# A change to a kernel

A Trainium2 kernel in raw Bass. Each change is traced through the code before it is run; then its result is given, and at the end why.

## The inputs

From the reference program:

~~~python
D_MODEL = 1024
BATCH = 1
SEQ = 512
DEPTH = 1
MEM_LEN = 256
CONV_CH = D_MODEL
CONV_K = 31
DIFF_HEADS = D_MODEL // 128
DIFF_HEAD_DIM = 64
DIFF_V_DIM = 2 * DIFF_HEAD_DIM
DIFF_WIDTH = DIFF_HEADS * DIFF_V_DIM
X_HEADS = 4
X_HEAD_DIM = D_MODEL // X_HEADS
X_WIDTH = X_HEADS * X_HEAD_DIM
N_BRANCH = 3
Q_BLOCK = 128
IN_SIZES = (
    2 * CONV_CH,
    CONV_CH,
    DIFF_WIDTH,
    DIFF_WIDTH,
    DIFF_WIDTH,
    DIFF_WIDTH,
    X_WIDTH,
    X_WIDTH,
    N_BRANCH * D_MODEL,
)
IN_COLS = sum(IN_SIZES)
IN_SPLITS = tuple(int(c) for c in np.cumsum(IN_SIZES)[:-1])
MIX_A = D_MODEL // 2
MIX_B = D_MODEL - MIX_A
CHUNK = 128
A_GROUPS = 4
A_GROUP_DIM = MIX_A // A_GROUPS
B_HEAD_DIM = 64
B_HEADS = MIX_B // B_HEAD_DIM
LORA_W = 64
LORA_A = 64
LORA_G = 160
RWKV_COLS = 3 * MIX_B + LORA_W + LORA_A + LORA_G
IN_COLS_2 = 2 * MIX_A + RWKV_COLS
FFN_HIDDEN = ((8 * D_MODEL + 3 * 256 - 1) // (3 * 256)) * 256
ALPHA = (2 * DEPTH) ** 0.25
LN_EPS = 1e-5
def setup_inputs(seed=0):
    out = dict(first_inputs(seed))
    for name, value in second_inputs(seed + 1).items():
        if name != "x":
            out[name + "_2"] = value
    return out
def setup_inputs(seed=0):
    import zlib
    import numpy as np
    out = dict(_drawn_inputs(seed))
    spreads = {}
    factors = {'mem_norm_g': 8.0,
     'conv_dw_b': 7.106,
     'conv_ln_g': 5.176,
     'conv_ln_b': 31.511,
     'diff_qn_g': 4.538,
     'diff_kn_g': 4.833,
     'lambda_q1': 3.237,
     'lambda_q2': 200.0,
     'diff_subln_g': 4.407,
     'x_qn_g': 8.0,
     'x_kn_g': 8.0,
     'emb_ln_b_2': 2.793,
     'b_ada_2': 4.839,
     'sg_ln_g_2': 29.589,
     'sg_ln_b_2': 64.0,
     'b_s_2': 7.138,
     'w_up_2': 8.0,
     'a0_2': 8.0,
     'a_up_2': 3.065,
     'k_k_2': 182.474,
     'k_a_2': 8.0,
     'r_k_2': 3.428,
     'lnx_g_2': 28.423,
     'lnx_b_2': 64.0,
     'ln1_b_2': 2.82,
     'ln2_b_2': 2.905}
    for name, (base, spread) in spreads.items():
        noise = np.random.default_rng([zlib.crc32(name.encode()), seed]).standard_normal(out[name].shape)
        drawn = base * np.exp(spread * noise) if base else spread * noise
        out[name] = __import__('jax').numpy.asarray(drawn.astype(out[name].dtype))
    for name, factor in factors.items():
        out[name] = (out[name] * factor).astype(out[name].dtype)
    return out
~~~

## The kernel

This version passes the check below. Parts that the changes do not touch are left out, as marked.

~~~python
import itertools
import math
import numpy as np
import concourse.bass as bass
from concourse import mybir
FP32 = mybir.dt.float32
FP32R = mybir.dt.float32r
ACT = mybir.ActivationFunctionType
ALU = mybir.AluOpType
AX = mybir.AxisListType.X
P = 128
D = 1024
S = 512
M = 256
KT = D // P
TT = S // P
MT = M // P
# ... lines 18 to 21 left out
X_HEADS = 4
X_DIM = D // X_HEADS
# ... lines 24 to 33 left out
LOG2_SHIFT = 20
LN_EXP = "natural_log_exp_and_others"
RAW, SPLIT = 4, 3
LEAD = {1: 5, 2: 6}
# ... lines 38 to 43 stand in the diff
COLUMN_VECTORS = [
    ("norm_g", D), ("mem_norm_g", D), ("conv_dw_b", D), ("conv_ln_g", D), ("conv_ln_b", D),
    ("diff_qn_g", HALF), ("diff_kn_g", HALF), ("diff_subln_g", P), ("x_qn_g", X_DIM), ("x_kn_g", X_DIM),
    ("emb_ln_g_2", D), ("emb_ln_b_2", D), ("mu_shift_2", 1824), ("w0_2", MIX), ("a0_2", MIX),
# ... lines 48 to 56 left out
W_IN_AT = {"conv_a": 0, "conv_b": 1024, "conv_gate": 2048, "dq": 3072, "dk": 4096, "dv": 5120,
           "d_gate": 6144, "xq": 7168, "x_gate": 8192, "merge": 9216}
GATE_OF = {0: 0, 1: 2, 2: 1}
def unit_plan():
    plan = []
    ada = [(("ada", v, k), "w_ada_2", "A", 0, v * D + k * P) for v in range(6) for k in range(KT)]
    def f(label, array, column):
        plan.append((label, array, "F", 0, column))
    def t(label, array, column):
        for pair in range(KT // 2):
            plan.append(((*label, pair), array, "T", 256 * pair, column))
# ... lines 68 to 70 left out
    def project(branch, w):
        for d in range(KT + LEAD[branch]):
            if d >= LEAD[branch]:
                f(("proj", branch, d - LEAD[branch]), w, (d - LEAD[branch]) * P)
                a()
            if d < KT:
                f(("merge", branch, d), "w_in", W_IN_AT["merge"] + GATE_OF[branch] * D + d * P)
                a()
    for n in range(KT):
# ... lines 80 to 93 stand in the diff
        if h == 0:
            for name, n in (("x_gate", 0), ("xq", 0), ("xq", 1), ("x_gate", 1)):
                f((name, n), "w_in", W_IN_AT[name] + n * P)
        for c in range(2) if h else ():
# ... lines 98 to 102 left out
        if h == 0:
            for d in range(KT):
                f(("proj", 0, d), "w_conv_proj", d * P)
                a()
    project(1, "w_x_proj")
    for h in range(HEADS):
# ... lines 109 to 111 left out
        if h in DV_AT:
            t(("dv", DV_AT[h]), "w_in", W_IN_AT["dv"] + DV_AT[h] * 512)
# ... lines 114 to 117 left out
    for half in range(2):
        t(("w_out", half), "w_out", half * 512)
    for n in range(4):
        f(("pu", n), "w_in_2", n * P)
    t(("pv", 0), "w_in_2", MIX)
    for n in SHIFT_ORDER:
        f(("rwkv", n), "w_in_2", 2 * MIX + n * P)
    for half in range(2):
        t(("w_out_2", half), "w_out_2", half * 512)
    for n in range(FT):
        f(("ffn_g", n), "w_ffn_in_2", n * P)
        f(("ffn_u", n), "w_ffn_in_2", FFN + n * P)
    for n in range(FT):
# ... lines 131 to 140 stand in the diff
    def up(self, *key):
        self.count += self.step
        if self.counting:
            assert key not in self.value, key
            self.value[key] = self.count
        assert self.value[key] == self.count, key
        return self.sem, self.step
    def at(self, *key):
        return self.sem, self.value.get(key, 1) if self.counting else self.value[key]
# ... lines 150 to 154 left out
    def up(self):
        self.count += 1
        return self.sem, 1
    def last(self):
        return self.sem, self.count
# ... lines 160 to 164 left out
    def take(self, engine, signal, *key):
        if self.free is not None:
            engine.wait_ge(*self.free[0].at(*self.free[1]))
        self.free = (signal, key)
        return self.ap
# ... lines 170 to 172 left out
    def take(self, engine, use, signal, *key):
        place = self.places[self.uses % len(self.places)]
        self.uses += 1
        assert self.of.get(use, place.ap) is place.ap, use
        self.of[use] = place.ap
        return place.take(engine, signal, *key)
# ... lines 179 to 189 left out
        self.nc, self.at, self.end = nc, at, end
# ... lines 191 to 199 left out
def view(t):
    return t.bitcast(FP32)
# ... lines 202 to 207 left out
def build(nc, dram, out):
# ... lines 209 to 214 left out
    def signal(name, step=1):
        signals.append(Signal(nc.alloc_semaphore(name), step))
        return signals[-1]
# ... lines 218 to 223 left out
    usable = Map(nc, (nc.sbuf_base + 31) // 32 * 32, nc.sbuf_usable_end)
    raw = [usable(f"raw{n}", [P, UNIT]) for n in range(RAW)]
    parts = [usable.pair(f"weight{n}", [P, UNIT]) for n in range(SPLIT)]
    scratch = [usable(f"scratch{n}", [P, S]) for n in range(8)]
    ident = usable("ident", [P, P])
    ones_all = usable("ones_all", [P, P])
# ... lines 230 to 236 stand in the diff
    x_gain = usable("x_gain", [P, 2])
    lam = usable("lam", [P, 8])
    Y_AT = usable.at
# ... lines 240 to 244 left out
    y_T = here("y_T", [P, KT, S])
    here = Map(nc, H_AT, B_AT)
    h_T = here.pair("h_T", [P, KT, S])
# ... lines 248 to 261 left out
    mem_T = here.pair("mem_T", [P, KT, M])
    kx_at = here.at
    k_x = here.pair("k_x", [P, KT, M])
# ... lines 265 to 346 left out
    bank_places = [Place(bank[:, :]) for bank in banks]
    def bank_ring(numbers):
        rings.append(Ring([bank_places[n] for n in numbers]))
# ... lines 350 to 356 stand in the diff
    half_places, last_places = bank_ring((0, 1, 2, 3)), bank_ring((3, 4, 5, 6, 7, 0, 1, 2))
    places = [Place(t[:, :]) for t in (*scratch, *more)]
    def place_ring(numbers, extra=()):
# ... lines 360 to 362 left out
    norm_ring, norm_ring_q = place_ring((8, 9, 0, 1)), place_ring((8, 9))
# ... lines 364 to 373 left out
    def column(name, n=0):
        at = COLUMN_AT[name] + n
        return columns[:, at:at + 1]
    def vector_columns(name, n=KT):
        return columns[:, COLUMN_AT[name]:COLUMN_AT[name] + n]
# ... lines 379 to 385 stand in the diff
    EPS6, EPS5, EPSG, SHIFT = eps[:, 0:1], eps[:, 1:2], eps[:, 2:3], eps[:, 3:4]
    class Mix:
        def __init__(self, part):
            self.part = part
# ... lines 390 to 397 stand in the diff
        return slice(n * size, (n + 1) * size)
    def grid(ap, c=P):
        return ap.rearrange("p (n c) -> p n c", c=c)
# ... lines 401 to 408 left out
    act_own = chain("act_own")
# ... lines 410 to 414 left out
    product = signal("product")
    taken = {"act": signal("taken_act"), "dve": signal("taken_dve")}
    x_loaded = [signal(f"x{t}_loaded", 16) for t in range(TT)]
    mem_loaded = [signal(f"mem{t}_loaded", 16) for t in range(MT)]
# ... lines 419 to 426 left out
    turned, turned_hi, turned_lo = signal("turned"), signal("turned_hi"), signal("turned_lo")
    conv_tapped, conv_done = signal("conv_tapped"), signal("conv_done")
    conv_mean, conv_centred = signal("conv_mean"), signal("conv_centred")
    conv_sq, conv_summed, conv_r = signal("conv_sq"), signal("conv_summed"), signal("conv_r")
    conv_normed, conv_silu, conv_gated = signal("conv_normed"), signal("conv_silu"), signal("conv_gated")
    branch_hi, branch_lo = signal("branch_hi"), signal("branch_lo")
# ... lines 433 to 438 stand in the diff
    p_turned, p_hi, p_lo = signal("p_turned"), signal("p_hi"), signal("p_lo")
    value, o_sq, o_sum = signal("o_value"), signal("o_sq"), signal("o_sum")
    o_r, o_normed, o_gated = signal("o_r"), signal("o_normed"), signal("o_gated")
# ... lines 442 to 465 left out
    def activate(act, o, i, func, bias=0.0, scale=1.0, accum=None):
        if func in (ACT.Exp, ACT.Ln) and table[0] != LN_EXP:
            act.preload_act_table_set(LN_EXP)
            table[0] = LN_EXP
        elif func not in (ACT.Exp, ACT.Ln, ACT.Copy, ACT.Square, ACT.Identity):
            table[0] = func
        if accum is None:
            return act.activation(o, i, func, bias=bias, scale=scale)
        return act.activation(o, i, func, bias=bias, scale=scale, accum_out=accum)
# ... lines 475 to 482 left out
    def feed_hi(act, count=1):
        for _ in range(count):
            n = progress["hi"]
            if n == len(weights_of):
                return
            progress["hi"] += 1
            u = weights_of[n]
            act.wait_ge(*(weight_scaled.at(u) if plan[u][0][0] == "ffn_out" else raw_loaded[u % RAW].at(u)))
            if n >= SPLIT:
                act.wait_ge(*given_back(weights_of[n - SPLIT]))
            act.activation(parts[n % SPLIT][0][:, :], raw[u % RAW][:, :], ACT.Copy).then_inc(*weight_hi.up(u))
    def lo_ready(u):
        return weight_lo_pool.at(u) if u in by_pool else weight_lo.at(u)
    def split_lo(engine, u, ready):
        hi, lo = parts[turn_of[u] % SPLIT]
        engine.wait_ge(*weight_hi.at(u))
        engine.tensor_tensor(lo[:, :], raw[u % RAW][:, :], view(hi[:, :]), ALU.subtract).then_inc(*ready.up(u))
# ... lines 500 to 520 left out
        for half in range(2):
# ... lines 522 to 539 left out
    def pool_program(pool):
        pool.memset(ident[:, :], 0.0).then_inc(*pool_own.up())
        pool.memset(ones_all[:, :], 1.0).then_inc(*pool_own.up())
        pool.memset(ones_head[:, :], 0.0).then_inc(*pool_own.up())
        pool.memset(EPS6, 1e-6).then_inc(*pool_own.up())
# ... lines 545 to 587 left out
        for half in range(2):
# ... lines 589 to 642 left out
    def feature_unit(pe, label, bank, rhs, width=S, mid=None, ready=None):
        u = index[label]
        hi, lo = parts[turn_of[u] % SPLIT]
        pe.wait_ge(*lo_ready(u))
        for k in range(KT):
            if ready:
                pe.wait_ge(*ready(k))
            done = mm3(pe, bank[:, 0:width], (hi[:, cut(k)], lo[:, cut(k)]), (rhs[0][:, k, 0:width], rhs[1][:, k, 0:width]),
                       k == 0, k == KT - 1)
            if k == KT // 2 - 1 and mid:
                mid()
        done.then_inc(*product.up(*label))
    def token_unit(pe, label, pair, out_banks, lhs, bank_of):
        for _ in token_steps(pe, label, pair, out_banks, lhs, bank_of):
            pass
    def token_steps(pe, label, pair, out_banks, lhs, bank_of):
        u = index[(*label, pair)]
        hi, lo = parts[turn_of[u] % SPLIT]
        tiles, last = TILES[label[0]], pair == KT // 2 - 1
        pe.wait_ge(*lo_ready(u))
        for t in range(tiles):
# ... lines 664 to 669 left out
            if last:
                done.then_inc(*product.up(*label, "tile", t))
            elif t == tiles - 1:
                done.then_inc(*product.up(*label, pair))
            yield
    def token_rows(pe, label, out_banks, lhs, turn):
        last = KT // 2 - 1
        for t in range(TT):
            for pair in range(1, last + 1):
# ... lines 679 to 685 left out
                if pair == last:
                    done.then_inc(*product.up(*label, "tile", t))
                elif t == TT - 1:
                    done.then_inc(*product.up(*label, pair))
            if t == 2:
                turn()
    def unit_bank(pe, label):
        return units.take(pe, label, taken[TAKEN_BY[label[0]]], *label)
# ... lines 694 to 701 left out
    def pe_turn_pair(pe, what, tiles, g, pair):
        for k in (2 * pair, 2 * pair + 1):
# ... lines 704 to 710 left out
            done.then_inc(*turned.up(what, g, k))
    def pe_turn_group(pe, what, tiles, g):
        for pair in range(KT // 2):
            pe_turn_pair(pe, what, tiles, g, pair)
    def pe_program(pe):
# ... lines 716 to 718 left out
        for n in range(KT - 1):
# ... lines 720 to 725 left out
            feature_unit(pe, ("merge", 0, n), unit_bank(pe, ("merge", 0, n)), h_T,
                         mid=(lambda: pe_conv_mean(pe, n - 1)) if n else None)
# ... lines 728 to 736 left out
    def pe_conv_mean(pe, n):
        bank = stats.take(pe, "mean", conv_normed, KT - 1) if n == 0 else stats["mean"]
        pe.wait_ge(*conv_done.at(n))
        done = pe.matmul(bank, ones_all[:, :], conv[:, n, :], start=n == 0, stop=n == KT - 1)
        if n == KT - 1:
            done.then_inc(*conv_mean.up())
    def pe_conv_squares(pe, n):
# ... lines 744 to 785 stand in the diff
            pe.wait_ge(*norm_lo.at("xq", h, 1))
        for c in range(2):
            done = mm3(pe, bank[:, 0:M], (q_x[h % 2][0][:, c, cut(t)], q_x[h % 2][1][:, c, cut(t)]),
                       (k_x[0][:, 2 * h + c, :], k_x[1][:, 2 * h + c, :]), c == 0, c == 1)
        done.then_inc(*score.up("x", h, t))
    def pe_cross_turn(pe, h, t):
        bank = side.take(pe, ("xt", h, t), p_lo, "x", h, t)
        pe.wait_ge(*mixed.at("x", h, t))
        for j in range(MT):
            done = pe.transpose(bank[:, cut(j)], p_ring["x", h, t][:, cut(j)], ident[:, :])
        done.then_inc(*p_turned.up("x", h, t))
    def pe_cross_value(pe, h, c):
        bank = side.take(pe, ("xo", h, c), o_gated, "x", h, c)
# ... lines 799 to 801 left out
        for j in range(MT):
            done = mm3(pe, bank, (v_x[0][:, j, cols], v_x[1][:, j, cols]), (p_T[0][:, j, :], p_T[1][:, j, :]), j == 0,
                       j == MT - 1)
        done.then_inc(*value.up("x", h, c))
    def pe_cross(pe):
# ... lines 807 to 812 left out
        def query_sum():
            bank = stats.take(pe, ("xq", h), norm_r, "xq", h)
            for c in range(2):
                pe.wait_ge(*norm_sq.at("xq", h, c))
                done = pe.matmul(bank, ones_all[:, :], norm_ring_q["xq", h, c], start=c == 0, stop=c == 1)
            done.then_inc(*norm_sum.up("xq", h))
        def second_value():
            pe_cross_value(pe, h - 1, 1)
        for h in range(X_HEADS):
            if h == 1:
# ... lines 823 to 825 left out
                pe.wait_ge(*norm_lo.at("xk", X_HEADS - 1, 1))
                pe.wait_ge(*v_lo.at("x", 1, MT - 1))
# ... lines 828 to 841 left out
            feature_unit(pe, ("x_gate", 2 * h + 1), unit_bank(pe, ("x_gate", 2 * h + 1)), h_T,
                         mid=second_value if later else query_sum)
# ... lines 844 to 861 left out
    def pe_diff_scores(pe, h, t):
        n = (t + 1) * P
        if t == 0:
            pe.wait_ge(*norm_lo.at("dq", h))
            pe.wait_ge(*norm_lo.at("dk", h))
# ... lines 867 to 871 left out
        bank = side.take(pe, ("dt", h, t), p_lo, "d", h, t)
# ... lines 873 to 877 left out
        bank = side.take(pe, ("do", h), o_normed, h)
# ... lines 879 to 885 left out
    def pe_diff_sum(pe, h):
        bank = stats.take(pe, ("do", h), o_r, h)
        pe.wait_ge(*o_sq.at(h))
        pe.matmul(bank, ones_all[:, :], o_ring[h], start=True, stop=True).then_inc(*o_sum.up(h))
    def pe_qk_sum(pe, what, h):
        bank = stats.take(pe, (what, h), norm_r, what, h)
        pe.wait_ge(*norm_sq.at(what, h))
        pe.matmul(bank, ones_head[:, :], norm_ring_d[what, h], start=True, stop=True).then_inc(*norm_sum.up(what, h))
    def pe_differential(pe):
# ... lines 895 to 912 left out
        def at_gate():
            pe_qk_sum(pe, "dk", h)
            if h > 0:
                pe_diff_scores(pe, h - 1, 3)
                pe_diff_turn(pe, h - 1, 1)
        for h in range(HEADS):
# ... lines 919 to 922 left out
            if h in DV_AT:
                half = DV_AT[h]
                out_banks = []
# ... lines 926 to 955 left out
    def pe_first_out(pe):
        for half in range(2):
            places = side if half == 0 else half_places
            out_banks = []
# ... lines 960 to 964 left out
    def pe_second_in(pe):
# ... lines 966 to 969 left out
        out_banks = []
        for pair in range(KT // 2):
# ... lines 972 to 993 left out
        bank = feature_banks(f).take(pe, ("w", f), act_f, f, "log_w")
        pe.matmul(bank, lora_w[0:HALF, cols], lora_in[0:HALF, :], start=True, stop=True).then_inc(*pe_f.up(f, "w"))
        bank = feature_banks(f).take(pe, ("a", f), act_f, f, "a")
        pe.matmul(bank, lora_w[HALF:P, cols], lora_in[HALF:P, :], start=True, stop=True).then_inc(*pe_f.up(f, "a"))
        yield
        bank = stats.take(pe, ("kk", f), dve_f, f, "clamped")
# ... lines 1000 to 1008 left out
        bank = stats.take(pe, ("bonus", f), dve_f, f, "bonus")
# ... lines 1010 to 1022 left out
    def pe_square(pe, bank, lhs, rhs, m, rows, lanes, start=True):
        return pe.matmul(bank[lanes, cut(m, CHUNK)], lhs(m, rows), rhs(m, rows), start=start, stop=start or m == 7)
    def pe_squares(pe, bank, lhs, rhs, start=True, crossed=False, turned=False):
# ... lines 1026 to 1099 left out
        pair = [wide.take(pe, ("GH", f, half), (act_c, dve_c)[half], f, "GH", half) for half in range(2)]
# ... lines 1101 to 1111 left out
        pair = [wide.take(pe, ("QP", f, part), dve_c, f, "Q", part) for part in range(2)]
# ... lines 1113 to 1122 left out
        pair = [wide.take(pe, ("ZY", f, part), act_c, f, "y0", part) for part in range(2)]
# ... lines 1124 to 1158 left out
        bank = state_banks(f).take(pe, ("later", f), dve_s, f, "later")
# ... lines 1160 to 1167 left out
        bank = state_banks(f).take(pe, ("mean", f), dve_s, f, "centred")
# ... lines 1169 to 1171 left out
        bank = state_banks(f).take(pe, ("var", f), act_s, f, "r")
# ... lines 1173 to 1175 left out
        bank = state_banks(f).take(pe, ("gate", f), dve_s, f, "y")
# ... lines 1177 to 1200 left out
        for half in range(2):
# ... lines 1202 to 1207 left out
        for pair in range(KT // 2 - 1):
            if pair == 2:
                pe.wait_ge(*yb_lo.at(1))
            yield from token_steps(pe, ("w_out_2", 0), pair, first_out, (Mix(0), Mix(1)),
                                   lambda t: side.take(pe, ("w_out_2", 0, t), moved, "mix", t, 0))
    def pe_second_out(pe):
        pe.wait_ge(*yb_lo.at(FW - 1))
        token_unit(pe, ("w_out_2", 0), KT // 2 - 1, first_out, (Mix(0), Mix(1)), None)
        out_banks = []
# ... lines 1217 to 1219 left out
    def pe_ffn(pe):
# ... lines 1221 to 1227 left out
        out_banks = {}
# ... lines 1229 to 1232 left out
        for n in range(FT - SPLIT):
# ... lines 1234 to 1243 left out
            done.then_inc(*product.up("ffn_out", n))
        for n in range(FT - SPLIT, FT):
            pe.wait_ge(*lo_ready(index["ffn_out", n]))
            pe.wait_ge(*hidden_lo.at(n))
            for half in range(2):
                done = last_product(0, half, n)
                if n == FT - 1:
                    done.then_inc(*product.up("ffn_out", n, "tile", 0, half))
        for t in range(1, TT):
            for half in range(2):
                for n in range(FT - SPLIT, FT):
                    done = last_product(t, half, n)
                done.then_inc(*product.up("ffn_out", FT - 1, "tile", t, half))
    def act_root(act, o, i, log, scale, bias, got):
        activate(act, log, i, ACT.Ln, bias=bias, scale=scale).then_inc(*act_own.up())
        act.wait_ge(*act_own.last())
        activate(act, o, log, ACT.Exp, scale=-0.5).then_inc(*got)
    def act_square_rows(act, what, t, source, loaded):
        act.wait_ge(*loaded.at())
        activate(act, junk[:, :], source[:, :], ACT.Square, accum=spot(what, "sq", t)).then_inc(*act_own.up())
        act.wait_ge(*act_own.last())
        act_root(act, spot(what, "r", t), spot(what, "sq", t), spot(what, "ln", t), 1.0 / D, EPS6, rooted.up(what, t))
    def act_turned(act, what, hi, gain, g, k):
        act.wait_ge(*turned.at(what, g, turned_last(what, k)))
        activate(act, hi[:, k, turned_columns(g)], turned_bank(what, g, k), ACT.Copy, scale=column(gain, k)).then_inc(
            *turned_hi.up(what, g, k))
    def act_take(act, label, o, func):
        act.wait_ge(*product.at(*label))
        activate(act, o, units[label], func).then_inc(*taken["act"].up(*label))
    def act_norm_root(act, what, h, bank, o, size, width=S):
        act.wait_ge(*norm_sum.at(what, h))
        act_root(act, o[:, 0:width], bank[:, 0:width], o[:, 0:width], 1.0 / size, EPS6, norm_r.up(what, h))
    def act_branch_hi(act, name, n, source, step):
        act.wait_ge(*step)
        act.activation(branch[0][:, n, :], source, ACT.Copy).then_inc(*branch_hi.up(name, n))
    def act_program(act):
# ... lines 1280 to 1288 left out
        for n in range(KT - 1):
# ... lines 1290 to 1296 left out
            act_take(act, ("merge", 0, n), y_T[:, n, :], ACT.Sigmoid)
            feed_hi(act)
            if n == 0:
                for t in range(MT):
                    act_square_rows(act, "mem", t, mem_in[t], mem_loaded[t])
                act.wait_ge(*c_loaded.at())
                activate(act, silu_row[:, :], silu_row[:, :], ACT.Silu).then_inc(*silu_row_ready.up())
            if 2 <= n < 6:
                for k in (2 * n - 4, 2 * n - 3):
                    act_turned(act, "mem", mem_T[0], "mem_norm_g", 0, k)
# ... lines 1307 to 1312 left out
        act_second_out(act)
        act_ffn(act)
    def act_conv_out(act, n):
# ... lines 1316 to 1332 stand in the diff
            act.activation(o, conv[:, n, :], ACT.Square).then_inc(*conv_sq.up(n))
        def silu(n):
            o = silu_ring.take(act, n, branch_lo, "conv", n)
            act.wait_ge(*conv_normed.at(n))
            activate(act, o, conv[:, n, :], ACT.Silu, bias=column("conv_ln_b", n), scale=column("conv_ln_g", n)).then_inc(
# ... lines 1338 to 1340 left out
        def values(half):
            for t in range(MT):
                act.wait_ge(*product.at("xv", half, "tile", t))
                act.activation(v_x[0][:, t, cut(half, 512)], value_places["xv", half, t], ACT.Copy).then_inc(*v_hi.up("x", half, t))
        n = KT - 1
        feed_hi(act)
# ... lines 1347 to 1387 stand in the diff
        act_root(act, stats["mean"], square_places["conv_sq"], r, 1.0 / D, EPS5, conv_r.up())
        values(0)
        act.wait_ge(*norm_lo.at("xk", X_HEADS - 1, 1))
# ... lines 1391 to 1397 left out
    def act_cross(act):
        def exps(h, t):
            o = p_ring.take(act, ("x", h, t), p_turned, "x", h, t)
            act.wait_ge(*top.at("x", h, t))
            activate(act, o[:, 0:M], side["xs", h, t][:, 0:M], ACT.Exp, bias=spot("x", h % 2, t, "top"),
                     accum=spot("x", h % 2, t, "sum")).then_inc(*expd.up("x", h, t))
        def turns(h, t):
# ... lines 1405 to 1407 left out
            act.activation(p_T[0][:, :, cut(t)], grid(side["xt", h, t][:, 0:M]), ACT.Copy).then_inc(*p_hi.up("x", h, t))
        def squares(h):
            for c in range(2):
                o = norm_ring_q.take(act, ("xq", h, c), norm_lo, "xq", h, c)
                act.wait_ge(*product.at("xq", 2 * h + c))
                act.activation(o, units["xq", 2 * h + c], ACT.Square).then_inc(*norm_sq.up("xq", h, c))
        def query_hi(h):
            for c in range(2):
                if h > 1 and c == 0:
                    act.wait_ge(*score.at("x", h - 2, TT - 1))
                act.wait_ge(*taken["dve"].at("xq", 2 * h + c))
                act.activation(q_x[h % 2][0][:, c, :], norm_ring_q["xq", h, c], ACT.Copy).then_inc(*norm_hi.up("xq", h, c))
# ... lines 1420 to 1422 left out
        def gated_hi(h, c):
            n = 2 * h + c
            if n == 0:
                act.wait_ge(*product.at("proj", 0, KT - 1))
# ... lines 1427 to 1479 left out
    def act_differential(act):
        def exps(h, t):
            n = (t + 1) * P
            act.wait_ge(*tops_ready.at(h, t))
            for m in range(2):
                s = s_ring["s", h, t, m][:, 0:n]
                activate(act, s, s, ACT.Exp, bias=spot("d", h % 2, t, "minus", n=2)[:, m:m + 1],
                         accum=spot("d", h % 2, t, "sum", n=2)[:, m:m + 1]).then_inc(*expd.up("d", h, t, m))
        def turns(h, t):
# ... lines 1489 to 1491 left out
            act.activation(a_T[0][:, 0:t + 1, cut(t)], grid(side["dt", h, t][:, 0:(t + 1) * P]), ACT.Copy).then_inc(
                *p_hi.up("d", h, t))
        def square(what, h):
            o = norm_ring_d.take(act, (what, h), norm_lo, what, h)
            act.wait_ge(*product.at(what, h))
# ... lines 1497 to 1540 left out
                    act.wait_ge(*product.at("dv", half, "tile", t))
# ... lines 1542 to 1605 left out
    def act_modulated(act, what, hi, n, g, features):
# ... lines 1607 to 1609 left out
        for k in features:
            full = modulated_ring.take(act, (what, g, k), turned_lo, what, g, k)[:, 0:M]
            act.wait_ge(*turned.at(what, g, turned_last(what, k)))
            activate(act, full, turned_bank(what, g, k), ACT.Identity, bias=fold[:, 2 * n + 1, k:k + 1],
                     scale=fold[:, 2 * n, k:k + 1]).then_inc(*modulated.up(what, g, k))
# ... lines 1615 to 1644 left out
            act.wait_ge(*product.at("pv", 0, "tile", t))
# ... lines 1646 to 1748 left out
    def act_states(act, f):
# ... lines 1750 to 1761 left out
        act.activation(y_b[:, f, 0, :], k_T[:, f, :], ACT.Copy).then_inc(*yb_hi.up(f))
# ... lines 1763 to 1767 left out
    def act_gate_rows(act, v):
        for half in range(2):
            act.wait_ge(*gate_sum.at(v, half))
            act.activation(gate_tiles[v][half][:, :], units["gate", v, half], ACT.Copy).then_inc(*gate_row.up(v, half))
# ... lines 1772 to 1781 left out
    def act_ffn(act):
        act_rows(act, "ln1", h3_T[0], 1)
        for n in range(FT):
# ... lines 1785 to 1788 left out
            act.wait_ge(*taken["dve"].at("ffn_u", n))
            act.activation(hidden[n][0][:, :], gate, ACT.Copy).then_inc(*hidden_hi.up(n))
# ... lines 1791 to 1793 left out
        for t in range(TT):
            mean, square = last_spots(t)
            act.wait_ge(*last_mean.at(t))
            activate(act, last_squares[:, :], x_rows[t][:, :], ACT.Square, bias=mean, accum=square).then_inc(*act_own.up())
            act.wait_ge(*act_own.last())
# ... lines 1799 to 1801 left out
    def fused(dve, o, a, scalar, b, op0, op1):
        return dve.scalar_tensor_tensor(out=o, in0=a, scalar=scalar, in1=b, op0=op0, op1=op1)
    def dve_rest(dve, o, full, hi, step):
        dve.wait_ge(*step)
        return dve.tensor_tensor(o, full, view(hi), ALU.subtract)
    def dve_turned(dve, what, pair, gain, g, k):
        dve.wait_ge(*turned_hi.at(what, g, k))
        fused(dve, pair[1][:, k, turned_columns(g)], turned_bank(what, g, k), column(gain, k),
              view(pair[0][:, k, turned_columns(g)]), ALU.mult, ALU.subtract).then_inc(*turned_lo.up(what, g, k))
    def dve_root_rows(dve, what, t, source):
        dve.wait_ge(*rooted.at(what, t))
        dve.tensor_scalar(source[:, :], source[:, :], spot(what, "r", t), None, ALU.mult).then_inc(*row_ready.up(what, t))
    def dve_branch_lo(dve, name, n, source):
        dve_rest(dve, branch[1][:, n, :], source, branch[0][:, n, :], branch_hi.at(name, n)).then_inc(*branch_lo.up(name, n))
# ... lines 1816 to 1818 left out
    def dve_row_stat(dve, what, t, source, pieces, done=0):
# ... lines 1820 to 1823 left out
        dve.bn_aggr(spot(ROW_SPOT[what], t, "mv", n=2), found).then_inc(*row_stat.up(what, t))
# ... lines 1825 to 1828 left out
    def dve_program(dve):
# ... lines 1830 to 1837 left out
        for n in range(KT):
            feed_lo(dve)
            dve.wait_ge(*taken["act"].at("conv_b", n))
            dve.wait_ge(*product.at("conv_a", n))
            mult(dve, u_pad[n % 2][:, PAD:PAD + S], units["conv_a", n], conv_gate_ring[n]).then_inc(*taken["dve"].up("conv_a", n))
# ... lines 1843 to 1854 left out
    def dve_taps(dve, n):
        def weight(j):
            return column("conv_dw", j * KT + n)
# ... lines 1858 to 1861 left out
        dve.wait_ge(*taken["dve"].at("conv_a", n))
        dve.tensor_scalar(o, u[:, 0:S], weight(0), column("conv_dw_b", n), ALU.mult, ALU.add).then_inc(*dve_own.up())
        for j in range(1, CONV_K):
            dve.wait_ge(*dve_own.last())
            done = fused(dve, o, u[:, j:j + S], weight(j), o, ALU.mult, ALU.add)
# ... lines 1867 to 1888 stand in the diff
                dve.wait_ge(*conv_mean.at())
            fused(dve, conv[:, n, :], stats["mean"], -1.0 / D, conv[:, n, :], ALU.mult, ALU.add).then_inc(*conv_centred.up(n))
        def normed(n):
# ... lines 1892 to 1898 left out
                normed(n + 2)
        def values(half):
            for t in range(MT):
# ... lines 1902 to 1915 stand in the diff
        values(0)
        for n in range(KT):
            gated(n)
        values(1)
        dve_branch_lo(dve, "conv", KT - 1, silu_ring[KT - 1])
    def dve_cross(dve):
        def tops(h, t):
            dve.wait_ge(*score.at("x", h, t))
            dve.tensor_reduce(spot("x", h % 2, t, "top"), side["xs", h, t][:, 0:M], AX, ALU.max, negate=True).then_inc(
                *top.up("x", h, t))
        def mix(h, t):
            p = p_ring["x", h, t][:, 0:M]
            dve.wait_ge(*expd.at("x", h, t))
            dve.reciprocal(spot("x", h % 2, t, "inverse"), spot("x", h % 2, t, "sum")).then_inc(*dve_own.up())
            dve.wait_ge(*dve_own.last())
            dve.tensor_scalar(p, p, spot("x", h % 2, t, "inverse"), None, ALU.mult).then_inc(*mixed.up("x", h, t))
        def turns(h, t):
            dve_rest(dve, p_T[1][:, :, cut(t)], grid(side["xt", h, t][:, 0:M]), p_T[0][:, :, cut(t)],
                     p_hi.at("x", h, t)).then_inc(*p_lo.up("x", h, t))
        def query_full(h):
            dve.wait_ge(*norm_r.at("xq", h))
            for c in (1, 0):
                fused(dve, norm_ring_q["xq", h, c], units["xq", 2 * h + c], x_gain[:, c:c + 1], norm_ring_q["xq", h, 0], ALU.mult,
                      ALU.mult).then_inc(*taken["dve"].up("xq", 2 * h + c))
        def query_lo(h):
            for c in range(2):
                dve_rest(dve, q_x[h % 2][1][:, c, :], norm_ring_q["xq", h, c], q_x[h % 2][0][:, c, :],
                         norm_hi.at("xq", h, c)).then_inc(*norm_lo.up("xq", h, c))
        def gate(h, c):
            n = 2 * h + c
            dve.wait_ge(*taken["act"].at("x_gate", n))
            dve.wait_ge(*value.at("x", h, c))
            mult(dve, x_gate_ring[n], side["xo", h, c], x_gate_ring[n]).then_inc(*o_gated.up("x", h, c))
        dve.tensor_scalar(x_gain[:, :], vector_columns("x_qn_g", 2), X_DIM ** -0.5, None, ALU.mult).then_inc(*dve_own.up())
        dve.wait_ge(*dve_own.last())
        for h in range(X_HEADS):
            later = h > 0
            if h == 1:
                feed_lo(dve, SPLIT)
                for d in range(KT):
                    feed_lo(dve)
                    dve.wait_ge(*taken["act"].at("merge", 0, d))
                    dve.wait_ge(*product.at("proj", 0, d))
                    mult(dve, y_T[:, d, :], units["proj", 0, d], y_T[:, d, :]).then_inc(*taken["dve"].up("proj", 0, d))
# ... lines 1960 to 2008 left out
    def dve_add_branch(dve, b, d, gates):
        dve.wait_ge(*taken["act"].at("merge", b, d))
        dve.wait_ge(*product.at("proj", b, d))
        mult(dve, gates[d], units["proj", b, d], gates[d]).then_inc(*taken["dve"].up("proj", b, d))
        dve.wait_ge(*taken["dve"].at("proj", b, d))
        dve.tensor_tensor(y_T[:, d, :], y_T[:, d, :], gates[d], ALU.add).then_inc(*y_added.up(b, d))
# ... lines 2015 to 2166 left out
            dve.wait_ge(*product.at("w_out", half, "tile", t))
# ... lines 2168 to 2251 left out
        dve.tensor_tensor(f_logw[:, :], f_total[:, :], f_logw[:, :], ALU.subtract).then_inc(*dve_f.up(f, "before"))
# ... lines 2253 to 2376 left out
        for half in range(2):
# ... lines 2378 to 2396 left out
            dve.wait_ge(*product.at("w_out_2", half, "tile", t))
# ... lines 2398 to 2435 left out
        dve.wait_ge(*product.at("ffn_out", FT - 1, "tile", t, half))
# ... lines 2437 to 2443 left out
        for half in range(2):
# ... lines 2445 to 2448 left out
        for half in range(2):
# ... lines 2450 to 2497 left out
        at = COLUMN_AT[name]
# ... lines 2499 to 2526 left out
~~~

## The check

Each version is built for the chip and then run in the instruction-level simulator with its race detector on. The run must end, and the outputs must be finite and agree with the reference within bounds. A version can fail by a data race, a semaphore race, a deadlock, NaN or inf, wrong values, a read of memory that it has not written, or a refusal by the build. The simulator fills memory that was never written with NaN and refuses most reads of bytes that still belong to an earlier tile.

## Change 1, to the kernel above

~~~diff
--- before.py
+++ after.py
@@ -38,6 +38,7 @@
 DV_AT = {0: 0, 5: 1}
 SHIFT_ORDER = (12, 13, 14, 0, 4, 1, 5, 8, 9, 2, 6, 10, 3, 7, 11)
 OUT_FEEDS = (4, 8, 12)
+KEY_TURN_PAIR = 1
 HEAD_STEPS = {6: 2, 7: 2, 8: 2, 9: 2, 10: 2, 11: 2, 12: 2, 13: 2, 14: 2}
 ROW_SPOT = {"emb": "even", "ln1": "odd", "ln2": "even", "sg": "sg"}
 Y_AT_STEP = {8: (0, 1), 9: (2,), 10: (3,), 11: (4,), 12: (5,), 13: (6,)}
@@ -80,14 +81,11 @@
         f(("conv_b", n), "w_in", W_IN_AT["conv_b"] + n * P)
         f(("conv_a", n), "w_in", W_IN_AT["conv_a"] + n * P)
         last = n == KT - 1
-        for i in (0, 1) if last else ():
-            f(("xk", i), "w_mem_kv", i * P)
+        if last:
+            t(("xk", 0), "w_mem_kv", 0)
         f(("conv_gate", n), "w_in", W_IN_AT["conv_gate"] + n * P)
-        for i in (2, 3) if last else ():
-            f(("xk", i), "w_mem_kv", i * P)
         f(("merge", 0, n), "w_in", W_IN_AT["merge"] + GATE_OF[0] * D + n * P)
-    for n in range(4, KT):
-        f(("xk", n), "w_mem_kv", n * P)
+    t(("xk", 1), "w_mem_kv", 512)
     for half in range(2):
         t(("xv", half), "w_mem_kv", D + half * 512)
     for h in range(X_HEADS):
@@ -131,10 +129,10 @@
         plan.append((("ffn_out", n), "w_ffn_out_2", "O", n * P, 0))
     assert not ada
     return plan
-TAKEN_BY = {"conv_b": "act", "conv_a": "dve", "conv_gate": "act", "merge": "act", "proj": "dve", "xk": "dve",
+TAKEN_BY = {"conv_b": "act", "conv_a": "dve", "conv_gate": "act", "merge": "act", "proj": "dve",
             "xq": "dve", "x_gate": "act", "dq": "dve", "dk": "dve", "d_gate": "act", "pu": "act",
             "ffn_g": "act", "ffn_u": "dve"}
-TILES = {"xv": MT, "dv": TT, "w_out": TT, "pv": TT, "w_out_2": TT, "ffn_out": TT}
+TILES = {"xk": MT, "xv": MT, "dv": TT, "w_out": TT, "pv": TT, "w_out_2": TT, "ffn_out": TT}
 class Signal:
     def __init__(self, sem, step=1):
         self.sem, self.step, self.count, self.value, self.counting = sem, step, 0, {}, True
@@ -230,7 +228,7 @@
     ones_head = usable("ones_head", [P, P])
     columns = usable("columns", [P, N_COLUMNS])
     eps = usable("eps", [P, 4])
-    small = usable("small", [P, 352])
+    small = usable("small", [P, 376])
     mod = usable("mod", [P, 6, KT])
     fold = usable("fold", [P, 4, KT])
     one_minus_ka = usable("one_minus_ka", [P, FW])
@@ -350,7 +348,7 @@
         return rings[-1]
     units, stats, side = bank_ring((0, 1, 2)), bank_ring((3,)), bank_ring((4, 5, 6, 7))
     feature_places = bank_ring((4, 5, 6, 7))
-    mem_places, key_places, key_sums = bank_ring((6, 7)), bank_ring((6, 7, 1)), bank_ring((2,))
+    mem_places, key_places = bank_ring((6, 7)), bank_ring((6, 7, 6, 7, 2, 1, 6, 7))
     value_places, square_places = bank_ring((0, 5, 1, 4)), bank_ring((4,))
     conv_places, silu_ring = ring([bank[:, :] for bank in banks[4:6]]), ring([bank[:, :] for bank in banks[6:8]])
     wide = bank_ring((0, 1, 2, 4, 5, 6, 7))
@@ -379,7 +377,7 @@
     small_of, small_at = {}, [0]
     def spot(*key, n=1):
         if key not in small_of:
-            assert small_at[0] + n <= 352
+            assert small_at[0] + n <= 376
             small_of[key] = small[:, small_at[0]:small_at[0] + n]
             small_at[0] += n
         return small_of[key]
@@ -390,8 +388,8 @@
         def __getitem__(self, key):
             lanes, k, tokens = key
             return y_a[self.part][lanes, k, tokens] if k < FW else y_b[lanes, k - FW, self.part, tokens]
-    def key_bank(h, c):
-        return key_places["xk", h][:, cut(c, M)]
+    def key_turned_bank(h, c):
+        return key_places["xk turned", h][:, cut(c, M)]
     def head_rows(m):
         return slice((m % 2) * HALF, (m % 2 + 1) * HALF)
     def cut(n, size=P):
@@ -433,6 +431,7 @@
     y_added, y_hi, y_lo = signal("y_added"), signal("y_hi"), signal("y_lo")
     norm_sq, norm_sum, norm_r = signal("norm_sq"), signal("norm_sum"), signal("norm_r")
     norm_hi, norm_lo = signal("norm_hi"), signal("norm_lo")
+    key_rooted, key_rows, key_turned = signal("key_rooted"), signal("key_rows"), signal("key_turned")
     v_hi, v_lo = signal("v_hi"), signal("v_lo")
     score, top, tops_ready = signal("score"), signal("top"), signal("tops_ready")
     expd, mixed = signal("expd"), signal("mixed")
@@ -744,42 +743,44 @@
         bank = square_places.take(pe, "conv_sq", conv_r) if n == 0 else square_places["conv_sq"]
         pe.wait_ge(*conv_sq.at(n))
         pe.matmul(bank, ones_all[:, :], sq_ring["conv", n], start=n == 0, stop=n == KT - 1).then_inc(*conv_summed.up(n))
-    def pe_key_sum(pe, h):
-        bank = key_sums.take(pe, ("k_sum", h), norm_r, "xk", h)
-        for c in range(2):
-            pe.wait_ge(*norm_sq.at("xk", h, c))
-            done = pe.matmul(bank[:, 0:M], ones_all[:, :], norm_ring["xk", h, c][:, 0:M], start=c == 0, stop=c == 1)
-        done.then_inc(*norm_sum.up("xk", h))
-    def pe_key_units(pe, h, mid=None):
-        key_places.take(pe, ("xk", h), norm_lo, "xk", h, 1)
-        for c in range(2):
-            feature_unit(pe, ("xk", 2 * h + c), key_bank(h, c), mem_T, M, mid=mid if c else None)
+    def pe_key_pair(pe, half, pair, out_banks):
+        token_unit(pe, ("xk", half), pair, out_banks, mem_T, lambda t: key_places.take(pe, ("xk", half, t), key_rows, half, t))
+    def pe_key_turn(pe, half):
+        for t in range(MT):
+            pe.wait_ge(*key_rows.at(half, t))
+        for h in (2 * half, 2 * half + 1):
+            key_places.take(pe, ("xk turned", h), norm_lo, "xk", h, 1)
+            for c in range(2):
+                for t in range(MT):
+                    done = pe.transpose(key_turned_bank(h, c)[:, cut(t)], norm_ring["xk", half, t][:, cut(2 * (h % 2) + c)], ident[:, :])
+            done.then_inc(*key_turned.up(h))
     def pe_last_tile(pe):
         n = KT - 1
-        def at_gate():
-            pe_key_sum(pe, 0)
         def at_merge():
             pe_conv_mean(pe, n - 1)
-            pe_key_sum(pe, 1)
+            pe_key_turn(pe, 0)
         feature_unit(pe, ("conv_b", n), unit_bank(pe, ("conv_b", n)), h_T)
         feature_unit(pe, ("conv_a", n), unit_bank(pe, ("conv_a", n)), h_T)
         pe.wait_ge(*turned_lo.at("mem", 0, KT - 1))
-        pe_key_units(pe, 0)
-        feature_unit(pe, ("conv_gate", n), unit_bank(pe, ("conv_gate", n)), h_T, mid=at_gate)
-        pe_key_units(pe, 1)
+        out_banks = []
+        for pair in range(KT // 2):
+            pe_key_pair(pe, 0, pair, out_banks)
+        feature_unit(pe, ("conv_gate", n), unit_bank(pe, ("conv_gate", n)), h_T)
         feature_unit(pe, ("merge", 0, n), unit_bank(pe, ("merge", 0, n)), h_T, mid=at_merge)
     def pe_keys(pe):
-        pe_key_units(pe, 2)
-        pe_key_units(pe, 3, mid=lambda: pe_conv_mean(pe, KT - 1))
-        pe_key_sum(pe, 2)
+        out_banks = []
+        for pair in range(KT // 2):
+            pe_key_pair(pe, 1, pair, out_banks)
+            if pair == 1:
+                pe_conv_mean(pe, KT - 1)
         for half in range(2):
             out_banks = []
             for pair in range(KT // 2):
                 token_unit(pe, ("xv", half), pair, out_banks, mem_T, lambda t: value_places.take(pe, ("xv", half, t), v_lo, "x", half, t))
                 for n in range(3 * pair, min(3 * pair + 3, KT)) if half == 0 else ():
                     pe_conv_squares(pe, n)
-                if half == 0 and pair == 0:
-                    pe_key_sum(pe, 3)
+                if half == 0 and pair == KEY_TURN_PAIR:
+                    pe_key_turn(pe, 1)
     def pe_cross_scores(pe, h, t):
         bank = side.take(pe, ("xs", h, t), expd, "x", h, t)
         if t == 0:
@@ -1316,17 +1317,23 @@
         act.wait_ge(*conv_tapped.at(n))
         act.activation(conv[:, n, :], conv_places["conv", n], ACT.Copy).then_inc(*conv_done.up(n))
     def act_keys(act):
-        def squares(h):
-            for c in range(2):
-                o = norm_ring.take(act, ("xk", h, c), norm_lo, "xk", h, c)
-                act.wait_ge(*product.at("xk", 2 * h + 1))
-                act.activation(o[:, 0:M], key_bank(h, c), ACT.Square).then_inc(*norm_sq.up("xk", h, c))
-        def root(h):
-            act_norm_root(act, "xk", h, key_sums["k_sum", h], norm_ring["xk", h, 0], X_DIM, M)
-        def key_hi(h):
-            for c in range(2):
-                act.wait_ge(*taken["dve"].at("xk", 2 * h + c))
-                act.activation(k_x[0][:, 2 * h + c, :], key_bank(h, c), ACT.Copy).then_inc(*norm_hi.up("xk", h, c))
+        def squares(half):
+            for t in range(MT):
+                o = norm_ring.take(act, ("xk", half, t), key_turned, 2 * half + 1)
+                act.wait_ge(*product.at("xk", half, "tile", t))
+                for m in range(2):
+                    activate(act, o[:, cut(m, X_DIM)], key_places["xk", half, t][:, cut(m, X_DIM)], ACT.Square,
+                             accum=spot("xk", half, "sq", n=4)[:, 2 * t + m:2 * t + m + 1]).then_inc(*act_own.up())
+        def root(half):
+            act.wait_ge(*act_own.last())
+            act_root(act, spot("xk", half, "r", n=4), spot("xk", half, "sq", n=4), spot("xk", half, "ln", n=4), 1.0 / X_DIM, EPS6,
+                     key_rooted.up(half))
+        def key_hi(half):
+            for h in (2 * half, 2 * half + 1):
+                act.wait_ge(*key_turned.at(h))
+                for c in range(2):
+                    activate(act, k_x[0][:, 2 * h + c, :], key_turned_bank(h, c), ACT.Copy, scale=column("x_kn_g", c)).then_inc(
+                        *norm_hi.up("xk", h, c))
         def centred_squares(n):
             o = sq_ring.take(act, ("conv", n), conv_summed, n)
             act.wait_ge(*conv_centred.at(n))
@@ -1347,41 +1354,37 @@
         act_take(act, ("conv_b", n), conv_gate_ring.take(act, n, taken["dve"], "conv_a", n), ACT.Sigmoid)
         feed_hi(act)
         feed_hi(act)
-        squares(0)
         act_conv_out(act, n - 1)
         feed_hi(act)
+        feed_hi(act)
+        feed_hi(act)
+        squares(0)
+        root(0)
         act_take(act, ("conv_gate", n), conv_gates[:, n, :], ACT.Silu)
-        root(0)
         feed_hi(act)
+        feed_hi(act)
+        act_take(act, ("merge", 0, n), y_T[:, n, :], ACT.Sigmoid)
         key_hi(0)
         feed_hi(act)
+        act_conv_out(act, n)
+        feed_hi(act)
+        feed_hi(act)
         squares(1)
+        root(1)
         feed_hi(act)
-        act_take(act, ("merge", 0, n), y_T[:, n, :], ACT.Sigmoid)
+        for n in range(2):
+            centred_squares(n)
         feed_hi(act)
-        root(1)
+        centred_squares(2)
+        centred_squares(3)
+        feed_hi(act)
         key_hi(1)
-        feed_hi(act)
-        act_conv_out(act, n)
-        squares(2)
-        feed_hi(act)
-        for n in range(3):
-            centred_squares(n)
-        root(2)
-        key_hi(2)
-        feed_hi(act)
-        squares(3)
-        centred_squares(3)
         centred_squares(4)
-        feed_hi(act)
         centred_squares(5)
-        root(3)
-        key_hi(3)
         feed_hi(act)
         centred_squares(6)
         feed_hi(act)
         centred_squares(7)
-        feed_hi(act)
         r = conv_r_ring.take(act, 0, conv_normed, KT - 1)
         act.wait_ge(*conv_summed.at(KT - 1))
         act.wait_ge(*conv_centred.at(KT - 1))
@@ -1867,22 +1870,25 @@
             done.then_inc(*(dve_own.up() if j < CONV_K - 1 else conv_tapped.up(n)))
             if j in (7, 15, 23):
                 feed_lo(dve)
-            if n == KT - 1 and j == 14:
-                dve_key_full(dve, 0)
-            if n == KT - 1 and j == 18:
-                dve_key_lo(dve, 0)
+            if n == KT - 1 and j == 20:
+                dve_key_rows(dve, 0)
             if j == 24 and 2 <= n < 6:
                 for k in (2 * n - 4, 2 * n - 3):
                     dve_turned(dve, "mem", mem_T, "mem_norm_g", 0, k)
-    def dve_key_full(dve, h):
-        dve.wait_ge(*norm_r.at("xk", h))
-        for c in (1, 0):
-            fused(dve, key_bank(h, c), key_bank(h, c), column("x_kn_g", c),
-                  norm_ring["xk", h, 0][:, 0:M], ALU.mult, ALU.mult).then_inc(*taken["dve"].up("xk", 2 * h + c))
-    def dve_key_lo(dve, h):
-        for c in range(2):
-            dve_rest(dve, k_x[1][:, 2 * h + c, :], key_bank(h, c), k_x[0][:, 2 * h + c, :],
-                     norm_hi.at("xk", h, 1)).then_inc(*norm_lo.up("xk", h, c))
+    def dve_key_rows(dve, half):
+        dve.wait_ge(*key_rooted.at(half))
+        for t in range(MT):
+            for m in range(2):
+                r = spot("xk", half, "r", n=4)[:, 2 * t + m:2 * t + m + 1]
+                done = dve.tensor_scalar(norm_ring["xk", half, t][:, cut(m, X_DIM)], key_places["xk", half, t][:, cut(m, X_DIM)], r, None,
+                                         ALU.mult)
+            done.then_inc(*key_rows.up(half, t))
+    def dve_key_lo(dve, half):
+        for h in (2 * half, 2 * half + 1):
+            dve.wait_ge(*norm_hi.at("xk", h, 1))
+            for c in range(2):
+                fused(dve, k_x[1][:, 2 * h + c, :], key_turned_bank(h, c), column("x_kn_g", c), view(k_x[0][:, 2 * h + c, :]), ALU.mult,
+                      ALU.subtract).then_inc(*norm_lo.up("xk", h, c))
     def dve_keys(dve):
         def centre(n):
             if n == 0:
@@ -1902,14 +1908,13 @@
                 dve_rest(dve, v_x[1][:, t, cut(half, 512)], value_places["xv", half, t], v_x[0][:, t, cut(half, 512)],
                          v_hi.at("x", half, t)).then_inc(*v_lo.up("x", half, t))
         feed_lo(dve, 13)
-        dve_key_full(dve, 1)
+        dve_key_lo(dve, 0)
+        for n in range(5):
+            centre(n)
+        dve_key_rows(dve, 1)
+        for n in range(5, KT):
+            centre(n)
         dve_key_lo(dve, 1)
-        for n in range(KT):
-            centre(n)
-        dve_key_full(dve, 2)
-        dve_key_lo(dve, 2)
-        dve_key_full(dve, 3)
-        dve_key_lo(dve, 3)
         dve.wait_ge(*conv_r.at())
         normed(0)
         normed(1)
~~~

### Trace

1. The hunks, in order.
 - A constant `KEY_TURN_PAIR = 1`.
 - `unit_plan`: eight "F" units `("xk", n)` become two "T" groups of four pairs.
 - `TAKEN_BY` loses "xk"; `TILES` gains it with MT = 2.
 - `small` and the assert of `spot` go from 352 to 376 columns.
 - `key_places` becomes banks (6,7,6,7,2,1,6,7); `key_sums` goes.
 - `key_bank` becomes `key_turned_bank`.
 - New signals `key_rooted`, `key_rows`, `key_turned`.
 - PE: token products, transposes, and new orders in `pe_last_tile` and `pe_keys`.
 - ACT: row squares, root, scaled `key_hi`, and a new order of `act_keys`.
 - DVE: `dve_key_rows` at tap 20, a new `dve_key_lo`, and a new order of `dve_keys`.

2. Space of `small`. Per half the new keys are "sq", "ln" and "r" at n=4, which is 12 columns, or 24 for two halves. 352 + 24 = 376, so the assert allows them. The growth is 96 bytes per partition.

3. Key banks, by the order of takes on PE. Half 0 tiles take banks 6 and 7; turned heads 0 and 1 take 6 and 7; half 1 tiles take 2 and 1; turned heads 2 and 3 take 6 and 7. Does a transpose overwrite rows still being read? Bank 6's tile is released by `key_rows, 0, 0`, and DVE's `tensor_scalar` is its last reader. For heads 2 and 3 the release is `norm_lo, "xk", h, 1` of heads 0 and 1, behind DVE's last read. Each `take` waits on that record, so reuse is ordered.

4. Banks 2 and 1 belong to `units` as well. Both rings are made from the same `bank_places`, so `Place.take` waits for the previous unit's `taken` signal. The value tile that later uses bank 1 waits on `key_rows.at(1, 1)`. These handovers hold.

5. Operand shapes. An xk tile is 128 tokens by 512 columns, one full bank, holding two heads of 256. `cut(2 * (h % 2) + c)` picks 128-wide blocks 0 to 3 of the `norm_ring` tile. A turned head fills columns c·256 + t·128, 512 fp32 in all. The transposes do not accumulate, so clearing the bank's bits harms no open group: merge's group, suspended at k=3, is in the units ring, not in banks 6 or 7. `tensor_scalar` has one PSUM tensor input, and `dve_key_lo` has one PSUM and one SBUF tensor, within the one-PSUM-input limit that the Trainium skill's PSUM page gives for VectorE.

6. Does half 0 make progress? PE finishes xk 0 and conv_gate, then merge calls `at_merge` after k=3, which waits for `key_rows.at(0, t)`. DVE gives these at tap 20 of n=7 after `key_rooted`. ACT gives that from `squares(0)`, `root(0)`, both before `act_take(... "merge", 0, n)`. ACT takes merge only afterwards, then runs `key_hi(0)`, whose `key_turned` comes from that same `at_merge`. No cycle among these printed waits. The details of `feed_lo` and `by_pool` are left out, so weight supply is not fully checked.

7. Half 1, up to the turn. ACT runs `conv_out(7)`, which gives `conv_done(7)`. PE's `pe_conv_mean(KT - 1)` after pair 1 of `pe_keys` needs exactly this. PE then does pairs 2 and 3, `squares(1)` and `root(1)` follow, and DVE does `centre` 0 to 4, `dve_key_rows(dve, 1)`, `centre` 5 to 7. The means of all eight tiles come from PE before any xv unit. So DVE can reach `dve_key_lo(dve, 1)`.

8. PE in the xv loop, half 0, written out.
 - pair 0: `token_unit`, then `pe_conv_squares` for n = 0, 1, 2.
 - pair 1: `token_unit`, then n = 3, 4, 5, then, since `pair == KEY_TURN_PAIR` is 1, `pe_key_turn(pe, 1)`.
 - pair 2: `token_unit`, then n = 6, 7.
 - pair 3: `token_unit`.
 Each `pe_conv_squares(n)` begins with `pe.wait_ge(*conv_sq.at(n))`. The turn therefore stands on PE behind waits for `conv_sq` 3, 4 and 5.

9. ACT over the same stretch, from the diff: `squares(1)`, `root(1)`, `feed_hi`, `centred_squares` 0 and 1, `feed_hi`, `centred_squares(2)`, `centred_squares(3)`, `feed_hi`, `key_hi(1)`, then `centred_squares(4)`, `centred_squares(5)`. `conv_sq` is raised only in `centred_squares`: `act.activation(o, conv[:, n, :], ACT.Square).then_inc(*conv_sq.up(n))`.

10. Can `key_hi(1)` be satisfied? For h = 2 it starts with `act.wait_ge(*key_turned.at(h))`. The sole increment of that value is `done.then_inc(*key_turned.up(h))` in `pe_key_turn(pe, 1)`. By step 8 PE reaches that only after `conv_sq.at(4)` and `conv_sq.at(5)`. By step 9 ACT raises value 4 only after `key_hi(1)`. ACT's stream waits in program order, and PE's matmuls start in program order. ACT waits on PE for `key_turned(2)`; PE waits on ACT for `conv_sq(4)`. The cycle closes on every schedule.

11. Could a count let PE pass early? `Signal.at` returns the exact count recorded at `up`. `conv_sq` after `centred_squares(3)` stands at 4, and `at(4)` asks for 5. Nothing else raises it. Three earlier `feed_hi` calls change no order between these two waits. The removed code had the last sum `pe_key_sum(pe, 3)` at pair 0, behind squares 0 to 2 only, and all of those precede `key_hi(1)` now; the turn at pair 1 is what adds 3, 4 and 5.

12. DVE after that: `dve_key_lo(dve, 1)` waits on `norm_hi.at("xk", 2, 1)` from the same blocked `key_hi(1)`, so it stops too. It does not break the cycle.

13. The remaining places. The `norm_ring` reuse by half 1 waits `key_turned, 1`, given before it is needed. `act_keys` has 16 printed feeds where it had 15; whether the extra one blocks depends on lead lines left out, and the cycle stands without it. Silu's reuse of banks 6 and 7 stands behind `conv_normed`, issued after `dve_key_lo(dve, 1)`.

14. Ranking: no wrong value or race is met before the xv stretch on the printed lines. The certain fault is the ACT/PE cycle of step 10, so the run should stop with PE waiting for `conv_sq(4)` and ACT for `key_turned(2)`.

Verdict before the run: it deadlocks (chance of passing: 3 in 100).

### Result

The version deadlocked.

~~~text
DeadlockException: Deadlock detected!
simulate(): machine quiescent with 41 timeline(s) still parked — deadlock:
  core 0 I-1164: parked on SemWait { wait: SyncWait { sync_type: semaphore, id: 162, ant_name: Some("key_turned"), wait_mode: sem_ge_imm, wait_value: Some(3), wait_reg: None }, receive_overhead_ns: 8 }
  core 0 I-342: parked on SemWait { wait: SyncWait { sync_type: semaphore, id: 112, ant_name: Some("weight_lo_pool"), wait_mode: sem_ge_imm, wait_value: Some(43), wait_reg: None }, receive_overhead_ns: 0 }
  core 0 I-3835: parked on SemWait { wait: SyncWait { sync_type: semaphore, id: 158, ant_name: Some("norm_hi"), wait_mode: sem_ge_imm, wait_value: Some(6), wait_reg: None }, receive_overhead_ns: 7 }
[cut]
~~~

## Trying a fix

Step 10 found it: `key_turned` at 3 is ACT's wait for head 2, `norm_hi` at 6 is DVE's wait behind it. `KEY_TURN_PAIR = 1` set it off. PE's line is cut. The repair can put the turn ahead of `conv_sq` 4 and 5; pair 0 does.

~~~diff
--- before.py
+++ after.py
@@ -39,5 +39,5 @@
 SHIFT_ORDER = (12, 13, 14, 0, 4, 1, 5, 8, 9, 2, 6, 10, 3, 7, 11)
 OUT_FEEDS = (4, 8, 12)
-KEY_TURN_PAIR = 1
+KEY_TURN_PAIR = 0
 HEAD_STEPS = {6: 2, 7: 2, 8: 2, 9: 2, 10: 2, 11: 2, 12: 2, 13: 2, 14: 2}
 ROW_SPOT = {"emb": "even", "ln1": "odd", "ln2": "even", "sg": "sg"}
~~~

After pair 0 PE waits only for squares 0 to 2, all ahead of `key_hi(1)` on ACT. The turn then needs `key_rows` 1, which follows `root(1)` and centre 4 on DVE, and `norm_lo` of heads 0 and 1, so the cycle opens. The banks stay 6 and 7. The main risk is the sixteenth feed: with one more unit fed ahead, a later wait in the left-out lines could block, a fault that this one would have hidden. Chance of passing: 84 in 100.

The patched version deadlocked.

~~~text
DeadlockException: Deadlock detected!
simulate(): machine quiescent with 58 timeline(s) still parked — deadlock:
  core 0 I-1183: parked on SemWait { wait: SyncWait { sync_type: semaphore, id: 113, ant_name: Some("product"), wait_mode: sem_ge_imm, wait_value: Some(47), wait_reg: None }, receive_overhead_ns: 8 }
  core 0 I-1185: parked on DeviceAcquire { device: Engine { engine: Activation, component: WAIT_STAGE }, role: OTHER, parts: DeviceParts { mask: 65535, mode: 0 } }
  core 0 I-344: parked on SemWait { wait: SyncWait { sync_type: semaphore, id: 112, ant_name: Some("weight_lo_pool"), wait_mode: sem_ge_imm, wait_value: Some(44), wait_reg: None }, receive_overhead_ns: 0 }
  core 0 I-3841: parked on SemWait { wait: SyncWait { sync_type: semaphore, id: 146, ant_name: Some("conv_r"), wait_mode: sem_ge_imm, wait_value: Some(1), wait_reg: None }, receive_overhead_ns: 7 }
[cut]
~~~

### A second try, on top of the first

The first cycle is gone: ACT is past `key_turned` 3, and a second fault that it hid shows. The message has `product` at 47 and `conv_r` at 1, with the rest cut. Units 0 to 29 raise `product` to 30; `("xk", 0)`, gate, merge and `("xk", 1)` bring 42; pairs 0 to 2 of `("xv", 0)` bring 45 and its tiles 46 and 47. So ACT stands in a feed, likely of unit 46, for pair 3. The printed order puts the sixteenth feed before `centred_squares(7)`, while PE waits for `conv_sq` 7 in `pe_conv_squares` before pair 3. DVE waits for the later `conv_r`. The change made 15 printed feeds 16. The repair can take that feed from before square 7; dropping it also restores the old total for the left-out feeds.

~~~diff
--- before.py
+++ after.py
@@ -1384,5 +1384,4 @@
         feed_hi(act)
         centred_squares(6)
-        feed_hi(act)
         centred_squares(7)
         r = conv_r_ring.take(act, 0, conv_normed, KT - 1)
~~~

Fifteen printed feeds remain, the count of the passing kernel, and the unit order has the same length. The last, likely unit 45, needs pair 2, which PE issues after squares 3 to 5, all given by then. Square 7 then follows without a wait for pair 3, whose weights are already fed. The left-out feeds start from the old position. What remains open is the numerical and race side of the new key path, not yet run to its end. Chance of passing: 88 in 100.

The patched version passed the check.

The last run passed, in the simulator and not on a chip. It shows that moving the turn to pair 0 and dropping the sixteenth feed suffice together; dropping the feed alone was not tested. That the feed was for unit 46 still rests on left-out lines. The patch cures both cycles. It gives up one unit fed ahead; the same feed placed after `centred_squares(7)` would also open the second cycle by the printed lines, untested.

## Why change 1 failed

The deciding rule comes from the code: each engine meets its waits in program order, so a wait must not stand before the step that the other engine needs in order to answer it. It holds for both faults. A `feed_hi` is such a wait too, since it issues `act.wait_ge(*given_back(weights_of[n - SPLIT]))`.

Before the change 14 feeds stood before `centred_squares(7)` and the fifteenth after it. In the patched version all 15 stand before it. By the numbering of the second try the fourteenth needs pair 1 and the fifteenth pair 2, so in neither version does that square wait for a product of pair 3.

A chip would be harmed too: the Trainium skill's page on debugging hangs lists unsatisfiable semaphore waits as a cause (not run).

The trace in hindsight. The verdict was right; steps 8 to 10 decided it. Step 13 is false in "The `norm_ring` reuse by half 1 waits `key_turned, 1`": `place_ring((8, 9, 0, 1))` has four places, and the four key tiles take one each, so half 1 does not reuse half 0's. Step 6 left weight supply open; the first run shows that half 0 got through. Step 14's PE wait on `conv_sq` for n = 4 follows from the code but is not in the cut message. Step 13 left the extra feed open; the second run shows that it did block, once the first cycle was gone, and the patched version has 15 printed feeds.

To carry over. When a step or a wait is moved or added on engines that wait for each other, list for each engine the waits that stand before the step that feeds the other, those inside weight feeds included, and check that none is raised only after that other engine's wait on the step.
